# A change to a kernel

A Trainium2 kernel in raw Bass for eight cores. Each change is traced through the code before it is run; then its result is given, and at the end why.

## The inputs

From the reference program:

~~~python
D_MODEL = 1024
BATCH = 4
SEQ = 4096
DEPTH = 1
ATTN_HEADS = 4
ATTN_HEAD_DIM = 64
ATTN_WIDTH = ATTN_HEADS * 2 * ATTN_HEAD_DIM
CONV_WIDTH = D_MODEL // 2
CONV_K = 3
Q_BLOCK = 128
NORM_EPS = 1e-6
LAMBDA_PARAM_STD = 0.1
IN_SPLITS = (
    ATTN_WIDTH,
    ATTN_WIDTH,
    ATTN_WIDTH,
    ATTN_WIDTH,
    CONV_WIDTH,
    CONV_WIDTH,
    CONV_WIDTH,
    CONV_WIDTH,
    D_MODEL,
    D_MODEL,
)
IN_COLS = sum(IN_SPLITS)
kernel_name = "hybrid_diffattn_shortconv_gated_merge"
def setup_inputs(seed: int = 0) -> dict:
    key = jax.random.key(seed)
    ks = jax.random.split(key, 16)
    f32 = jnp.float32
    nrm = lambda k, shape, s: jax.random.normal(k, shape, f32) * s
    return {
        "x": nrm(ks[0], (BATCH, SEQ, D_MODEL), 1.0),
        "w_in": nrm(ks[1], (DEPTH, D_MODEL, IN_COLS), D_MODEL ** -0.5),
        "lambda_q1": nrm(ks[2], (DEPTH, ATTN_HEAD_DIM), LAMBDA_PARAM_STD),
        "lambda_k1": nrm(ks[3], (DEPTH, ATTN_HEAD_DIM), LAMBDA_PARAM_STD),
        "lambda_q2": nrm(ks[4], (DEPTH, ATTN_HEAD_DIM), LAMBDA_PARAM_STD),
        "lambda_k2": nrm(ks[5], (DEPTH, ATTN_HEAD_DIM), LAMBDA_PARAM_STD),
        "subln_gain": 1.0 + nrm(ks[6], (DEPTH, 2 * ATTN_HEAD_DIM), 0.02),
        "conv_w": nrm(ks[7], (DEPTH, CONV_K, CONV_WIDTH), CONV_K ** -0.5),
        "w_attn_o": nrm(ks[8], (DEPTH, ATTN_WIDTH, D_MODEL), ATTN_WIDTH ** -0.5),
        "w_conv_o": nrm(ks[9], (DEPTH, CONV_WIDTH, D_MODEL), CONV_WIDTH ** -0.5),
        "b_merge": nrm(ks[10], (DEPTH, 2 * D_MODEL), 0.01),
        "w_out": nrm(ks[11], (DEPTH, D_MODEL, D_MODEL), D_MODEL ** -0.5),
        "g_pre": 1.0 + nrm(ks[12], (DEPTH, D_MODEL), 0.02),
        "g_post": 1.0 + nrm(ks[13], (DEPTH, D_MODEL), 0.02),
    }
~~~

## The kernel

This version passes the check below. Parts that the changes do not touch are left out, as marked.

~~~python
import contextlib
import math
import ml_dtypes
import numpy as np
import concourse.bass as bass
import concourse.mybir as mybir
from concourse.bass_utils import run_bass_kernel_spmd
F32 = mybir.dt.float32
BF16 = mybir.dt.bfloat16
AF = mybir.ActivationFunctionType
ALU = mybir.AluOpType
D = 1024
KC = 8
# ... lines 14 to 17 left out
LAM_INIT = 0.8 - 0.6 * math.exp(-0.3 * 0)
SLOPES = [2.0 ** (-8.0 * (i + 1) / 4) for i in range(4)]
NPT = 3
NZ = 2
NR = 6
NX, NXN = 6, 4
# ... lines 24 to 36 stand in the diff
BLOCKS.append((2, 0))
NBLK = len(BLOCKS)
def group_units(s):
    def full(j):
        return [(j, [(qb, qb) for qb in range(4)], False)]
    def diag(dl, place=None):
        return [(4 * s + dl, [(qb, qb if place is None else place) for qb in range(dl, 4)], True)]
# ... lines 44 to 50 left out
GROUPS = [(s, h) for one, two in ((3, 0), (2, 1)) for h in range(4) for s in (one, two)]
S_ORDER = [3, 0, 2, 1]
UNITS = []
for g_, (s_, h_) in enumerate(GROUPS):
    gu_ = group_units(s_)
    UNITS += [(g_, s_, h_, u_, k_ == 0, k_ == len(gu_) - 1) for k_, u_ in enumerate(gu_)]
NU = len(UNITS)
NG = len(GROUPS)
# ... lines 59 to 64 stand in the diff
    n, kds = PIECES[p]
    _, s, h, segs, _, _ = UNITS[n]
    at = {}
    for j, cols, _ in segs:
        for qb, cb in cols:
            at[cb] = float(SLOPES[h] * 256.0 * (j - (4 * s + qb if h == 0 else 4 * s + 1.5)))
    runs = []
    for cb in sorted(at):
# ... lines 73 to 79 left out
def av_list(n, kds, masked):
    _, s, h, segs, first, _ = UNITS[n]
    order = []
    for j, cols, dg in segs:
        for k, (qb, cb) in enumerate(cols):
            if (dg and k == 0) == masked:
                order += [(kd, m, qb, cb, j) for kd in kds for m in range(2)]
    if first:
        order.sort(key=lambda x: (2 if x[1] == 0 else 0) + (x[2] == 3) * (1 if x[1] else -1))
    elif h:
        order.sort(key=lambda x: (x[0], x[1]))
    return order
def key_query_steps():
# ... lines 93 to 113 stand in the diff
def deal():
    order = {"pe": [], "act": [], "dve": [], "pool": []}
    clock = {"pe": 0.0, "act": 0.0, "dve": 0.0, "pool": 0.0}
    lag = {"pe": 0.22, "act": 0.13, "dve": 0.13, "pool": 0.15}
    end = {}
    def did(eng, item, cost):
        order[eng].append(item)
        clock[eng] += cost
        end[item] = clock[eng] + lag[eng]
# ... lines 123 to 129 left out
    sides = []
    conv = []
    for q in range(16 + CONV_LAG):
        if q < 16:
            conv += ([("halo", q // 4)] if q % 4 == 0 else []) + [("cc", q // 4, q % 4), ("cx", q // 4, q % 4)]
        if q >= CONV_LAG:
            conv += [("cb", (q - CONV_LAG) // 4, (q - CONV_LAG) % 4), ("zc", (q - CONV_LAG) // 4, (q - CONV_LAG) % 4)]
    kq = [("kq", *x) for x in KQ_LATE]
# ... lines 138 to 144 stand in the diff
    att_done = 0
    vec = []
# ... lines 147 to 175 stand in the diff
            return x
        return None
    while True:
        if (nx["qk"] == len(PIECES) and nx["av"] == len(PIECES) and not avm and len(sides) == NSIDE and cur is None
                and not vec and not pool_q and nx["epi"] == NG and nx["tr"] == NG):
            break
        eng = min(clock, key=lambda k: (clock[k], k))
        now = clock[eng]
        cands = []
        if eng == "pe":
            p = nx["qk"]
            if p < len(PIECES):
                n, kds = PIECES[p]
                prior = []
                for kd in kds:
                    q = p - 1
                    while q >= 0 and kd not in PIECES[q][1]:
                        q -= 1
# ... lines 194 to 200 stand in the diff
            p = nx["av"]
            if p < len(PIECES):
                n = PIECES[p][0]
                g, s, h, segs, first, last = UNITS[n]
                t = when(("exp", p))
                if first and p == PIECES_OF[n][0] and g:
                    t = None if avm or t is None else when(("exp", p), ("epi", g - 1))
                if t is not None:
                    cands.append((t, 2, ("av", p)))
            if avm:
# ... lines 211 to 225 stand in the diff
                PIECES[min(nx["exp"], len(PIECES) - 1)][1][0] - PIECES[min(nx["av"], len(PIECES) - 1)][1][0])
            ahead = side_time / total_side - (att_done / total_att if total_att else 0.0)
            pick = None
            if ready:
                def rank(c):
                    kind = c[2][0]
                    if kind == "qk":
# ... lines 233 to 241 left out
                pick = ready[0][2]
                if pick[0] in ("side", "open") and ahead >= AHEAD_MAX and nx["av"] < len(PIECES):
                    pick = None
            if pick is None:
                times = [c[0] for c in cands if c[0] > now]
                clock["pe"] = max(now + 0.02, min(times + [now + 0.3]))
                continue
# ... lines 249 to 255 stand in the diff
                k = len(av_list(n, kds, False))
                att_done += k / 4.0
                did("pe", pick, 0.0567 * k)
                if n in MASKED and pick[1] == PIECES_OF[n][-1]:
                    avm.append(n)
                if UNITS[n][5] and pick[1] == PIECES_OF[n][-1] and n not in MASKED:
# ... lines 262 to 269 left out
            else:
                if pick[0] == "open":
                    x = pick[1]
                    if x[0] == "kq":
                        kq.pop(0)
                    elif x[0] in ("z", "tr"):
                        nx[x[0]] += 1
                    else:
# ... lines 278 to 283 stand in the diff
                item = ("side", len(sides) - 1, k)
                did("pe", item, cost)
# ... lines 286 to 292 stand in the diff
                    vec.append(("out", len(sides) - 1))
            continue
        if eng == "act":
            p = nx["exp"]
            if p < len(PIECES):
                n = PIECES[p][0]
# ... lines 299 to 329 left out
        if eng == "dve":
            for item in vec:
# ... lines 332 to 380 left out
                elif kind == "tap":
# ... lines 382 to 389 left out
                    cost, rank = (0.49 if k == 2 else 0.75), (1.5 if ("cb", q // 4, q % 4) in sides else TAP_RANK)
                elif kind == "cgate":
                    t = when(("zc_in", item[1]))
# ... lines 393 to 400 stand in the diff
                clock["dve"] = max(now + 0.02, min(times + [now + 0.3]))
                continue
            ready.sort(key=lambda c: c[1])
            item, cost = ready[0][2:]
            vec.remove(item)
            did("dve", item, cost)
# ... lines 407 to 413 stand in the diff
                    end["z_in", x[1]] = end[item]
                    vec.append(("zgain", x[1]))
                elif x[0] == "cx":
                    q = 4 * x[1] + x[2]
                    end["cx_in", q] = end[item]
                    pool_q.append(("halo_in", q))
                    vec += [("tap", q, 2), ("tap", q, 1), ("tap", q, 0)]
                elif x[0] == "zc":
                    q = 4 * x[1] + x[2]
# ... lines 423 to 431 stand in the diff
            elif kind == "ms":
                pool_q.append(("rs", item[1]))
                vec += [("gate", item[1], qb) for qb in range(4)]
            continue
        for item in pool_q:
            if item[0] == "halo_in":
                need, cost = [("cx_in", item[1])], 0.4
                if item[1] >= 2:
                    need.append(("tap", item[1] - 2, 0))
            elif item[0] == "rs":
                need, cost = [("ms", item[1])], 1.25
# ... lines 443 to 449 stand in the diff
            times = [c[0] for c in cands]
            clock["pool"] = max(now + 0.02, min(times + [now + 0.3]))
            continue
        item, cost = ready[0][1:]
        pool_q.remove(item)
# ... lines 455 to 463 stand in the diff
        self.seen = {}
    def wait_ge(self, sem, value):
        if self.seen.get(id(sem), 0) < value:
            self.seen[id(sem)] = value
            self.engine.wait_ge(sem, value)
def build_program():
# ... lines 470 to 485 left out
    fsc_d = din("fsc", [128, 8])
# ... lines 487 to 493 stand in the diff
    mask_rank = {n: k + 1 for k, n in enumerate(MASKED)}
    av_rank, group_rank = {}, {}
    for item in order["pe"]:
        if item[0] in ("av", "avm"):
            av_rank[item] = len(av_rank) + 1
            n_ = PIECES[item[1]][0] if item[0] == "av" else item[1]
# ... lines 500 to 505 stand in the diff
        w_order += [32 + j, 40 + j, ("y", j)]
    with contextlib.ExitStack() as st:
        K = 1024
        ARENA_BYTES = 212736
        arena = st.enter_context(nc.sbuf_tensor("arena", [128, ARENA_BYTES // 2], BF16))
        psum = st.enter_context(nc.psum_tensor("psum", [128, 8, 512], F32))
        def reg(off, nbytes, dt):
            assert off + nbytes <= ARENA_BYTES, (off, nbytes)
            a = arena[:, off // 2:(off + nbytes) // 2]
            return a.bitcast(F32) if dt == F32 else a
        def bank(b):
            return psum[:, b, :]
# ... lines 518 to 520 left out
        def take(n):
            nonlocal o
            r = o
            o += (n + 63) // 64 * 64
            return r
# ... lines 526 to 567 left out
        wk = [reg(take(2 * K), 2 * K, BF16).rearrange("p (a b) -> p a b", a=KC) for _ in range(4)]
        wq = [reg(take(2 * K), 2 * K, BF16).rearrange("p (a b) -> p a b", a=KC) for _ in range(4)]
# ... lines 570 to 573 left out
        ring = [reg(a, 2 * K, BF16).rearrange("p (a b) -> p a b", a=KC) for a in [take(2 * K) for _ in range(4)] + late_ring]
        wz_off = take(8 * K)
        wz = reg(wz_off, 8 * K, BF16).rearrange("p (a b) -> p a b", a=KC)
        sz_off = take(4 * K)
        sz = [reg(sz_off + i * 2 * K, 2 * K, F32).rearrange("p (b n) -> p b n", b=4) for i in range(2)]
        gconvT = reg(take(16 * K), 16 * K, BF16).rearrange("p (c t) -> p c t", c=4)
        side_off = o
        ccs = reg(take(2 * K), 2 * K, F32)
        prod = [reg(take(2112), 2080, F32).rearrange("p (b n) -> p b n", b=4) for _ in range(2)]
# ... lines 583 to 588 stand in the diff
        tmp = [reg(v_off + 16 * K + i * 2 * K, 2 * K, F32) for i in range(8)]
        assert side_off + NOS * 4 * K <= ARENA_BYTES
# ... lines 591 to 614 left out
        d_x = [sem(f"x_landed{b}") for b in range(NX)]
# ... lines 616 to 623 left out
        d_ring = [sem(f"ring_landed{i}") for i in range(NR)]
# ... lines 625 to 649 left out
        s_prob = sem("probabilities_stored")
# ... lines 651 to 657 left out
        s_full = sem("side_tile_full")
        s_out = sem("side_tile_taken")
        s_tanh = sem("side_tanh")
# ... lines 661 to 692 left out
        def oacc(m, qb):
            bk, k = (4 + m, qb) if qb < 3 else (6, m)
# ... lines 695 to 699 left out
        def sync_program(engine):
            sp = Once(engine)
            def x_load(n):
# ... lines 703 to 706 left out
                engine.dma_start(out=xring[n % NX][0:rows_of(n), :], in_=x_source(n)).then_inc(d_x[n % NX], 16)
# ... lines 708 to 734 left out
            sp.wait_ge(s_out, NSIDE)
# ... lines 736 to 748 left out
        def tensor_program(engine):
# ... lines 750 to 755 left out
            def transposes(n):
                if n >= NBLK:
                    return
                rows, nb, bk = rows_of(n), n % NXN, n % 2
# ... lines 760 to 767 left out
            def values(n):
                kd, i = BLOCKS[n]
                pe.wait_ge(s_ht, n + 1)
                if n >= 2:
                    pe.wait_ge(s_v, n - 1)
                for kc in range(KC):
                    pe.wait_ge(d_wv[kc // 2], 16)
                    h = hTo[:, kc, i * 128:(i + 1) * 128] if kd == 0 else hTp[(i // 4) % 2][:, kc, (i % 4) * 128:(i % 4 + 1) * 128]
# ... lines 776 to 782 stand in the diff
            tile = 0
            for n in range(NBLK):
                if n < EARLY:
                    values(n)
# ... lines 787 to 791 left out
                for what, kd, t, h in KQ_STEPS[n]:
# ... lines 793 to 796 left out
                    pe.wait_ge((d_wk if what == "k" else d_wq)[h], 16)
# ... lines 798 to 804 left out
            pe.wait_ge(s_kq, len(KQ_EARLY))
            def scores(p):
# ... lines 807 to 813 stand in the diff
                    while q >= 0 and kd not in PIECES[q][1]:
                        q -= 1
                    if q >= 0:
                        pe.wait_ge(s_prob, q + 1)
                    for j, cols, _ in segs:
# ... lines 819 to 826 left out
            def products(n, kds, masked):
# ... lines 828 to 832 left out
                for kd, m, qb, cb, j in av_list(n, kds, masked):
                    acc, bk = oacc(m, qb)
                    if opened.get(bk) != g and g:
                        pe.wait_ge(s_epi, 8 * (g - 1) + {5: 5, 6: 7, 4: 8}[bk])
                    mm = engine.matmul(acc, lhsT=PT[n % NPT][:, 2 * kd + m, cb * 128:(cb + 1) * 128], rhs=V[:, kd * 16 + j, h, :],
                                       start=(opened.get(bk) != g), stop=last, skip_group_check=True)
                    opened[bk] = g
# ... lines 840 to 849 stand in the diff
                    pe.wait_ge(d_wz, 16)
                    qb = k // 2
                    for kc in range(4 * (k % 2), 4 * (k % 2) + 4):
                        i0 = (4 * s + qb) * 128
# ... lines 854 to 860 stand in the diff
                                           start=(k == 0 and kc == 0), stop=(kc == KC - 1), skip_group_check=True)
                elif x[0] == "tr":
                    g = x[1]
                    pe.wait_ge(s_gate, 4 * g + 4)
                    for qb in range(4):
# ... lines 866 to 872 stand in the diff
                    mm.then_inc(s_full, 1)
            for item in order["pe"]:
                if item[0] == "qk":
                    scores(item[1])
                elif item[0] == "av":
                    n, kds = PIECES[item[1]]
                    pe.wait_ge(s_prob, item[1] + 1)
                    products(n, kds, False)
                elif item[0] == "avm":
                    products(item[1], (0, 1), True)
                else:
# ... lines 884 to 897 stand in the diff
                    mm.then_inc(s_gatemm, 1)
                pe.wait_ge(d_ring[(w + 2) % NR], ring_landed(w + 2))
                for br, half in ((0, gattnT), (1, gconvT)):
                    if m >= 2:
                        pe.wait_ge(s_mprod, 2 * (m - 2) + br + 1)
                    if m < 4:
                        if br == 0:
# ... lines 905 to 912 stand in the diff
                    mm.then_inc(s_branch, 1)
            pe.wait_ge(d_wo, 16)
            for n in range(NB):
                i = OUT[n]
                b0 = 2 * (n % 4)
                pe.wait_ge(s_y, 4 * (KC - 1) + S_ORDER.index(i // 4) + 1)
# ... lines 919 to 928 left out
        def scalar_program(engine):
            act = Once(engine)
            def statistics(n):
# ... lines 932 to 934 left out
                act.wait_ge(d_x[b], x_landed(n))
# ... lines 936 to 939 left out
                engine.activation(out=sd0[0:rows, n:n + 1], in_=ss0[0:rows, n:n + 1], func=AF.Sqrt, bias=S_EPSD[0:rows, :],
                                  scale=1.0 / D).then_inc(s_root, 1)
# ... lines 942 to 944 left out
            for n in range(NBLK):
# ... lines 946 to 953 left out
                for what, kd, t, h in KQ_STEPS[n]:
                    act.wait_ge(s_kqmm, tile + 1)
                    engine.copy(out=kq_dst(what, kd, t, h), in_=bank(4 + tile % 4)).then_inc(s_kq, 1)
                    tile += 1
            def exponentials(p):
# ... lines 959 to 965 left out
                ins.then_inc(s_prob, 1)
            def side_tanh(i):
                x = SIDES[i]
                slot = tanh_slot(x)
                users = [k for k in tanh_tiles if k < i and tanh_slot(SIDES[k]) == slot]
                if users:
                    y = SIDES[users[-1]]
                    if y[0] == "z":
                        act.wait_ge(s_out, users[-1] + 1)
# ... lines 975 to 981 stand in the diff
                else:
                    side_tanh(item[1])
            for m in range(NM):
                j = m // 4
                for br in range(2):
                    act.wait_ge(s_gatemm, 2 * m + br + 1)
# ... lines 988 to 990 left out
                    engine.activation(out=tmp[u], in_=bank(4 * (m % 2) + br), func=AF.Tanh, scale=0.5,
                                      bias=bm[:, 8 * br + j:8 * br + j + 1]).then_inc(s_mtanh, 1)
            def out_root(n):
                act.wait_ge(s_eps4, 1)
                engine.activation(out=sdf[:, n:n + 1], in_=ssf[:, n:n + 1], func=AF.Sqrt, bias=S_EPSD, scale=1.0 / D).then_inc(s_oroot, 1)
            for n in range(NB - 1):
                b0 = 2 * (n % 4)
# ... lines 998 to 1003 left out
            b0 = 2 * (n % 4)
# ... lines 1005 to 1013 left out
        def vector_program(engine):
            ve = Once(engine)
            engine.memset(att_t[0:1, 0:128], 1.0).then_inc(s_onerow, 1)
            for half in range(2):
                ve.wait_ge(s_grow, half + 1)
                engine.tensor_copy(out=gpre[:, half * 512:(half + 1) * 512], in_=bank(6 + half)).then_inc(s_gpre, 1)
# ... lines 1020 to 1031 left out
            def store_block(n):
# ... lines 1033 to 1037 left out
                elif kd == 1:
                    dst = hTp[(i // 4) % 2][:, :, (i % 4) * 128:(i % 4 + 1) * 128]
                    if i >= 8:
                        ve.wait_ge(s_kqmm, max(k for k, x in enumerate(KQ_EARLY) if x[0] == "k" and x[1:3] == (1, i // 4 - 2)) + 1)
# ... lines 1042 to 1084 left out
            def mask_diagonals(n):
# ... lines 1086 to 1092 left out
                    mv = mask.unsqueeze(2).broadcast_to([128, 4, w, 128])
                ve.wait_ge(s_prob, PIECES_OF[n][-1] + 1)
# ... lines 1095 to 1101 stand in the diff
                elif x[0] == "z":
                    g = x[1]
                    ve.wait_ge(s_tanh, tanh_rank[i])
                    if g >= NZ:
                        ve.wait_ge(s_gate, 4 * (g - NZ) + 4)
                    engine.scalar_tensor_tensor(out=sz[g % NZ].rearrange("p b n -> p (b n)"), in0=tt[tanh_slot(x)], scalar=1.0, in1=bank(bk),
                                                op0=ALU.add, op1=ALU.mult).then_inc(s_out, 1)
                elif x[0] == "halo":
                    if x[1]:
                        ve.wait_ge(s_halo, 4 * x[1])
                    engine.tensor_copy(out=hcc, in_=bank(bk)[:, 0:32]).then_inc(s_hcopy, 1)
                    ve.wait_ge(s_hcopy, x[1] + 1)
                    engine.tensor_tensor(out=hpair, in0=bank(bk)[:, 32:64].rearrange("p (b n) -> p b n", b=NB),
                                         in1=hcc.rearrange("p (b n) -> p b n", b=NB), op=ALU.mult).then_inc(s_out, 1)
                elif x[0] == "tr":
                    s, h = GROUPS[x[1]]
                    engine.tensor_copy(out=gattnT[:, h, s * 512:(s + 1) * 512], in_=bank_bf16(bk)[:, 0:512]).then_inc(s_out, 1)
                else:
# ... lines 1120 to 1122 left out
                    if x[0] == "cc":
                        engine.tensor_copy(out=ccs, in_=bank(bk)).then_inc(s_out, 1)
                    elif x[0] == "cx":
                        ve.wait_ge(s_out, side_at["cc", c, t] + 1)
                        if q >= 2:
                            ve.wait_ge(s_tap, 3 * (q - 2) + 3)
                        engine.tensor_tensor(out=prod[b][:, :, 2:130], in0=bank(bk).rearrange("p (b n) -> p b n", b=4),
                                             in1=ccs.rearrange("p (b n) -> p b n", b=4), op=ALU.mult).then_inc(s_out, 1)
                    elif x[0] == "cb":
                        ve.wait_ge(s_tap, 3 * q + 3)
                        engine.tensor_tensor(out=utf, in0=bank(bk), in1=utf, op=ALU.mult).then_inc(s_out, 1)
                    else:
                        ve.wait_ge(s_tanh, tanh_rank[i])
                        ve.wait_ge(s_out, side_at["cb", c, t] + 1)
                        if q >= 2:
                            ve.wait_ge(s_cgate, q - 1)
                        engine.tensor_tensor(out=zr[b], in0=bank(bk), in1=utf, op=ALU.mult).then_inc(s_out, 1)
            def tap(q, k):
                c, t = q // 4, q % 4
                b = t % 2
                if k == 2:
                    ve.wait_ge(s_out, side_at["cx", c, t] + 1)
                    if q >= 2:
                        ve.wait_ge(s_out, side_at["zc", (q - 2) // 4, (q - 2) % 4] + 1)
# ... lines 1147 to 1153 left out
            def conv_gate(q):
                c, t = q // 4, q % 4
                ve.wait_ge(s_out, side_at["zc", c, t] + 1)
                engine.scalar_tensor_tensor(out=gconvT[:, c, t * 512:(t + 1) * 512], in0=tt[tanh_slot(("zc", c, t))], scalar=1.0, in1=zr[t % 2],
                                            op0=ALU.add, op1=ALU.mult).then_inc(s_cgate, 1)
# ... lines 1159 to 1194 left out
            def head_gate(g, qb):
# ... lines 1196 to 1198 left out
                if g >= 2:
                    ve.wait_ge(s_full, side_at["tr", g - 2] + 1)
                engine.scalar_tensor_tensor(out=gat[ob][:, qb, :], in0=oraw[ob][:, qb, :], scalar=S_RS[ob][:, qb:qb + 1],
                                            in1=sz[g % NZ][:, qb, :], op0=ALU.mult, op1=ALU.mult).then_inc(s_gate, 1)
            def z_gain(g):
                ve.wait_ge(s_out, side_at["z", g] + 1)
                gv = gainb.unsqueeze(1).broadcast_to([128, 4, 128])
                engine.tensor_tensor(out=sz[g % NZ], in0=sz[g % NZ], in1=gv, op=ALU.mult).then_inc(s_zgain, 1)
# ... lines 1207 to 1225 left out
            for m in range(NM):
                for br in range(2):
                    u = (2 * m + br) % 8
                    ve.wait_ge(s_mtanh, 2 * m + br + 1)
                    ve.wait_ge(s_branch, 2 * m + br + 1)
# ... lines 1231 to 1233 left out
            for n in range(NB - 1):
                b, b0 = n % NOS, 2 * (n % 4)
# ... lines 1236 to 1248 left out
            b, b0 = n % NOS, 2 * (n % 4)
            ve.wait_ge(d_out[b], 16 * (n // NOS))
            for half in range(2):
                cols = slice(half * 512, half * 512 + 512)
                ve.wait_ge(s_osq, n + half + 1)
                engine.tensor_tensor(out=ostage[b][:, cols], in0=bank(b0 + half), in1=gpost[:, cols], op=ALU.mult).then_inc(s_tail, 1)
# ... lines 1255 to 1264 left out
        def gpsimd_program(engine):
            po = Once(engine)
            engine.memset(S_EPSD, EPS).then_inc(s_eps, 1)
            engine.memset(S_NEGH, -0.5).then_inc(s_eps, 1)
            for q in range(4):
                engine.dma_start(out=wv[q], in_=w_wide[0][:, q * 1024:(q + 1) * 1024].rearrange("p (a b) -> p a b", a=2)).then_inc(d_wv[q], 16)
# ... lines 1271 to 1278 stand in the diff
                engine.tensor_copy(out=V[:, kd * 16:kd * 16 + 16, :, 128:130],
                                   in_=fone[:, kd * 8:kd * 8 + 8].rearrange("p (h e) -> p h e", h=4).unsqueeze(1).broadcast_to(
                                       [128, 16, 4, 2])).then_inc(s_ones, 1)
            po.wait_ge(s_normed, NBLK)
            engine.dma_start(out=wz, in_=w_wide[1].rearrange("p (a b) -> p a b", a=KC)).then_inc(d_wz, 16)
            def weight(w):
                src = w_order[w]
                src = w_y[src[1]] if isinstance(src, tuple) else w_chunk[src]
                engine.dma_start(out=ring[w % NR], in_=src.rearrange("p (a b) -> p a b", a=KC)).then_inc(d_ring[w % NR], 16)
            for w in range(4):
                weight(w)
            po.wait_ge(s_vmm, 2 * NB)
            for w in range(4, 6):
                weight(w)
            for item in order["pool"]:
                if item[0] == "halo_in":
                    q = item[1]
                    c, t = q // 4, q % 4
                    po.wait_ge(s_out, side_at["halo", c] + 1)
                    if q >= 2:
                        po.wait_ge(s_tap, 3 * (q - 2) + 3)
                    engine.tensor_copy(out=prod[t % 2][:, :, 0:2], in_=hpair[:, 4 * t:4 * t + 4, :]).then_inc(s_halo, 1)
                elif item[0] == "rs":
                    g = item[1]
                    ob = g % 2
                    po.wait_ge(s_ms, 2 * g + 2)
                    if g >= 2:
                        po.wait_ge(s_gate, 4 * (g - 2) + 4)
                    engine.tensor_tensor(out=S_RS[ob], in0=S_MS[ob], in1=S_NEGH, op=ALU.pow).then_inc(s_rs, 1)
                    po.wait_ge(s_rs, 2 * g + 1)
# ... lines 1309 to 1316 stand in the diff
            for m in range(NM):
                j, t = m // 4, S_ORDER[m % 4]
                u = (2 * m) % 8
# ... lines 1320 to 1326 stand in the diff
            engine.memset(S_EPSD, 4.0 * EPS).then_inc(s_eps4, 1)
            for n in range(NB - 2):
                b = n % NOS
                po.wait_ge(d_xres[b], 16 * (n // NOS + 1))
                po.wait_ge(s_oscale, n + 1)
                engine.tensor_tensor(out=ostage[b], in0=ostage[b], in1=xres[b], op=ALU.add).then_inc(s_oadd, 1)
        with nc.Block() as block:
            @block.sync
            def _(engine):
                sync_program(engine)
            @block.scalar
            def _(engine):
                scalar_program(engine)
            @block.tensor
            def _(engine):
                tensor_program(engine)
            @block.vector
            def _(engine):
                vector_program(engine)
            @block.gpsimd
            def _(engine):
# ... lines 1348 to 1393 left out
        per_r.append((mask, f.reshape(128, 8), np.ascontiguousarray(np.stack([hi, lo], axis=3).reshape(128, 16))))
# ... lines 1395 to 1404 left out
        in_maps.append(dict(x_perm=x_perm, x_halo=x_halo.reshape(32, D), mask=per_r[r][0], fsc=per_r[r][1], fone=per_r[r][2],
                            **shared))
# ... lines 1407 to 1413 left out
~~~

## The check

Each version is built for the chip and then run in the instruction-level simulator with its race detector on. The run must end, and the outputs must be finite and agree with the reference within bounds. A version can fail by a data race, a semaphore race, a deadlock, NaN or inf, wrong values, a read of memory that it has not written, or a refusal by the build. The simulator fills memory that was never written with NaN and refuses most reads of bytes that still belong to an earlier tile.

## Change 1, to the kernel above

~~~diff
--- before.py
+++ after.py
@@ -24,13 +24,14 @@
 NOS = 4
 EARLY = 10
 PIECE_KDS = ((0,), (1,))
-KQ_FIRST = True
 Z_AHEAD = 0
 PACE = 0.3
-BACKLOG = 3.5
+BACKLOG = 3
 AHEAD_MAX = 0.5
 CONV_LAG = 1
 TAP_RANK = 5
+WHOLE_OF = (1, 1)
+KQ_QUOTA = 0.85
 BLOCKS = []
 for t_ in range(4):
     BLOCKS += [(0, 4 * t_ + d_) for d_ in range(4)] + [(1, 4 * t_ + d_) for d_ in range(4)]
@@ -59,6 +60,8 @@
 PIECES = [(n, kds) for n in range(NU) for kds in PIECE_KDS]
 PIECES_OF = [[p for p, (n, _) in enumerate(PIECES) if n == u] for u in range(NU)]
 MASKED = [n for n in range(NU) if any(dg for _, _, dg in UNITS[n][3])]
+def whole(n):
+    return n % WHOLE_OF[1] < WHOLE_OF[0]
 def ncols(n):
     return sum(len(cols) for _, cols, _ in UNITS[n][3])
 def exp_calls(p):
@@ -93,21 +96,29 @@
     waiting, steps, quota = [], [[] for _ in range(NBLK)], 0.0
     for n in range(NBLK):
         kd, i = BLOCKS[n]
-        quota += 0.0 if n < 4 else 1.0 if kd == 1 else 2.0
+        quota += 0.0 if n < 4 else KQ_QUOTA
         while quota >= 1.0 and waiting and n < NBLK - 1:
             quota -= 1.0
             steps[n].append(waiting.pop(0))
         if kd == 2:
-            waiting.sort(key=lambda x: (x[3], x[0] != "q"))
-            while waiting[0][3] == 0:
-                steps[n].append(waiting.pop(0))
+            steps[n] += waiting
         elif i % 4 == 3:
-            waiting += [("k", kd, i // 4, h) for h in range(4)]
-            if kd == 1:
-                waiting += [("q", 0, i // 4, h) for h in range(4)]
-    return steps, waiting
-KQ_STEPS, KQ_LATE = key_query_steps()
+            t = i // 4
+            if kd == 0:
+                waiting.append(("k", 0, t, 0))
+            else:
+                waiting += [("k", 1, t, h) for h in range(4) if t < 3 or h == 0] + [("q", 0, t, 0)]
+    return steps
+def late_tiles():
+    out = []
+    for h in range(1, 4):
+        out += [("k", 1, 3, h)] + [("k", 0, t, h) for t in range(4)] + [("q", 0, t, h) for t in S_ORDER]
+    return out
+KQ_STEPS, KQ_LATE = key_query_steps(), late_tiles()
 KQ_EARLY = [x for step in KQ_STEPS for x in step]
+KQ_RING = {("k", 2): 0, ("q", 2): 1, ("k", 3): 2, ("q", 3): 3}
+CONV_W = 4
+MERGE_W = 20
 SIDE_STEPS = {"kq": 8, "z": 8, "halo": 2, "cc": 8, "cx": 8, "cb": 8, "zc": 8, "tr": 1}
 SIDE_MM = {"kq": 0.2155, "z": 0.228, "halo": 0.22, "cc": 0.2155, "cx": 0.2155, "cb": 0.2155, "zc": 0.2155, "tr": 0.23}
 NSIDE = len(KQ_LATE) + 2 * NG + 4 + 4 * 16
@@ -138,7 +149,8 @@
     nx = {"qk": 0, "av": 0, "exp": 0, "z": 0, "tr": 0, "mask": 0, "epi": 0, "w": 0, "conv": 0}
     avm = []
     cur = None
-    bank_free = 0.0
+    bank_free = {7: 0.0}
+    banks = []
     total_side = sum(SIDE_STEPS[x[0]] * SIDE_MM[x[0]] for x in kq + conv) + NG * (1.83 + 0.23)
     total_att = sum(ncols(n) for n in range(NU))
     side_time = 0.0
@@ -147,29 +159,30 @@
     tanhs = []
     pool_q = []
     wneed = {"cc": 0, "cx": 1, "cb": 2, "zc": 3}
-    for w in range(6):
-        end["w", w] = -20.0
-    nx["w"] = 6
+    for w in range(NR):
+        end["w", w] = 7.0 + w
+    end["wz"] = 6.0
     def av_of_unit(n):
         out = [("av", p) for p in PIECES_OF[n]]
         return out + ([("avm", n)] if n in MASKED else [])
     def side_pick(now):
         g = UNITS[min(PIECES[min(nx["qk"], len(PIECES) - 1)][0], NU - 1)][0]
-        if kq and KQ_FIRST:
-            return kq[0]
         if nx["tr"] < NG and all(("gate", nx["tr"], qb) in end for qb in range(4)) and end["gate", nx["tr"], 3] <= now + 0.1:
             return ("tr", nx["tr"])
         z = nx["z"]
-        if z < NG and (z <= g + Z_AHEAD) and (z < NZ or ("gate", z - NZ, 3) in end):
+        if z < NG and (z <= g + Z_AHEAD) and (z < NZ or ("gate", z - NZ, 3) in end) and now >= end["wz"]:
             return ("z", z)
+        if kq:
+            w = KQ_RING.get((kq[0][1], kq[0][4]))
+            return kq[0] if w is None or end["w", w] <= now else None
         if nx["conv"] < len(conv):
             x = conv[nx["conv"]]
             if x[0] == "halo":
                 if x[1] and ("halo_in", 4 * x[1] - 1) not in end:
                     return None
-                ws = (4 * x[1], 4 * x[1] + 1)
+                ws = (CONV_W + 4 * x[1], CONV_W + 4 * x[1] + 1)
             else:
-                ws = (4 * x[1] + wneed[x[0]],)
+                ws = (CONV_W + 4 * x[1] + wneed[x[0]],)
             t = when(*[("w", w) for w in ws])
             if t is None or t > now:
                 return None
@@ -194,7 +207,9 @@
                     if q >= 0:
                         prior.append(("exp", q))
                 _, s, h, segs, first, last = UNITS[n]
-                late = [x for x in KQ_LATE if x[3] == h]
+                if p == PIECES_OF[n][0] and len(PIECES_OF[n]) == 2 and p and whole(n):
+                    prior.append(("exp", p - 1))
+                late = [x for x in KQ_LATE if x[3] == h and (x[0] == "k" or x[2] == s)]
                 t = when(*prior, *[("sideout", "kq", *x) for x in late])
                 if t is not None:
                     cands.append((t, 0, ("qk", p)))
@@ -211,15 +226,16 @@
                 t = when(("mask", avm[0]))
                 if t is not None:
                     cands.append((t, 1.5, ("avm", avm[0])))
-            x = None
+            if len(bank_free) == 1 and nx["exp"] == len(PIECES):
+                bank_free.update({b: end["exp", len(PIECES) - 1] for b in range(4)})
             if cur is not None:
                 cands.append((0.0, 1, ("side",)))
-            elif now >= bank_free:
+            elif now >= min(bank_free.values()):
                 x = side_pick(now)
                 if x is not None:
                     cands.append((0.0, 1, ("open", x)))
-            elif bank_free < 1e8:
-                cands.append((bank_free, 9, None))
+            elif min(bank_free.values()) < 1e8:
+                cands.append((min(bank_free.values()), 9, None))
             ready = [c for c in cands if c[0] <= now and c[2]]
             backlog = sum(len(av_list(*PIECES[p], False)) for p in range(nx["av"], nx["exp"]) if end["exp", p] <= now) / 8.0
             slack = (PIECES[min(nx["exp"], len(PIECES) - 1)][0] - PIECES[min(nx["av"], len(PIECES) - 1)][0]) + 0.5 * (
@@ -249,7 +265,8 @@
             if pick[0] == "qk":
                 n, kds = PIECES[pick[1]]
                 nx["qk"] += 1
-                did("pe", pick, len(kds) * (0.04 + 0.0535 * ncols(n)))
+                mode = 0.0 if order["pe"] and order["pe"][-1][0] == "qk" else 0.21
+                did("pe", pick, mode + len(kds) * 0.0535 * ncols(n))
             elif pick[0] == "av":
                 n, kds = PIECES[pick[1]]
                 nx["av"] += 1
@@ -278,6 +295,8 @@
                         nx["conv"] += 1
                     cur = [x, 0]
                     sides.append(x)
+                    banks.append(min(bank_free, key=lambda b: (bank_free[b], -b)))
+                    bank_free[banks[-1]] = 1e9
                 x, k = cur
                 cost = SIDE_MM[x[0]]
                 side_time += cost
@@ -286,7 +305,6 @@
                 cur[1] += 1
                 if cur[1] == SIDE_STEPS[x[0]]:
                     cur = None
-                    bank_free = 1e9
                     end["full", len(sides) - 1] = end[item]
                     if x[0] in ("z", "zc"):
                         tanhs.append(len(sides) - 1)
@@ -393,8 +411,10 @@
                     cost, rank = 0.7, 5
                 if t is not None:
                     cands.append((t, rank, item, cost))
-            first_out = [x for x in vec if x[0] == "out"]
-            cands = [c for c in cands if c[2][0] != "out" or c[2] == first_out[0]]
+            heads = {}
+            for x in vec:
+                heads.setdefault(x[0], x)
+            cands = [c for c in cands if c[2] == heads[c[2][0]]]
             ready = [c for c in cands if c[0] <= now]
             if not ready:
                 times = [c[0] for c in cands]
@@ -407,7 +427,7 @@
             kind = item[0]
             if kind == "out":
                 x = sides[item[1]]
-                bank_free = end[item]
+                bank_free[banks[item[1]]] = end[item]
                 if x[0] == "kq":
                     end[("sideout", *x)] = end[item]
                 elif x[0] == "z":
@@ -423,9 +443,9 @@
                     end["zc_in", q] = end[item]
                     vec.append(("cgate", q))
                 if x[0] in wneed and x[2] == 3:
-                    w = 4 * x[1] + wneed[x[0]] + 6
-                    if w < 24:
-                        pool_q.append(("w", w))
+                    pool_q.append(("w", CONV_W + 4 * x[1] + wneed[x[0]] + NR))
+                if x[0] == "kq" and x[4] > 1 and x == ("kq", *[y for y in KQ_LATE if (y[0], y[3]) == (x[1], x[4])][-1]):
+                    pool_q.append(("w", KQ_RING[x[1], x[4]] + NR))
             elif kind == "epi":
                 vec += [("sq", item[1], qb) for qb in range(4)] + [("ms", item[1])]
                 nx["epi"] += 1
@@ -443,7 +463,7 @@
             else:
                 need, cost = [], 0.6
             t = when(*need)
-            if t is not None:
+            if t is not None and item == [x for x in pool_q if x[0] == item[0]][0]:
                 cands.append((t, item, cost))
         ready = [c for c in cands if c[0] <= now]
         if not ready:
@@ -455,9 +475,9 @@
         did("pool", item, cost)
         if item[0] == "w":
             end[item] += 7.0
-    return order, sides, clock
+    return order, sides, banks
 def tanh_slot(x):
-    return x[1] % 2 if x[0] == "z" else x[2] % 2
+    return 2 + x[1] % 2 if x[0] == "z" else x[2] % 2
 class Once:
     def __init__(self, engine):
         self.engine = engine
@@ -487,7 +507,7 @@
     fone_d = din("fone", [128, 16], BF16)
     w_y = din("w_y", [KC, 128, KC * 128])
     out_own = nc.dram_tensor("out_own", [NOWN, D], F32, kind="ExternalOutput").ap()
-    order, SIDES, _ = deal()
+    order, SIDES, SIDE_BANK = deal()
     side_at = {x: i for i, x in enumerate(SIDES)}
     tanh_tiles = [i for i, x in enumerate(SIDES) if x[0] in ("z", "zc")]
     tanh_rank = {i: k + 1 for k, i in enumerate(tanh_tiles)}
@@ -500,6 +520,8 @@
             group_rank[UNITS[n_][0]] = len(av_rank)
     unit_rank = [max([av_rank["av", p] for p in PIECES_OF[n]] + ([av_rank["avm", n]] if n in MASKED else [])) for n in range(NU)]
     w_order = []
+    for h in (2, 3):
+        w_order += [4 + h, h]
     for c in range(4):
         w_order += [20 + c, 24 + c, 16 + c, 28 + c]
     for j in range(KC):
@@ -583,6 +605,7 @@
         ut = [reg(take(2 * K), 2 * K, F32).rearrange("p (b n) -> p b n", b=4) for _ in range(2)]
         tt = [reg(take(2 * K), 2 * K, F32) for _ in range(2)]
         zr = [reg(take(2 * K), 2 * K, F32) for _ in range(2)]
+        tt += [reg(take(2 * K), 2 * K, F32) for _ in range(2)]
         assert o <= ARENA_BYTES, o
         yT = reg(kt_off, 32 * K, BF16).rearrange("p (j t) -> p j t", j=KC)
         wo = reg(v_off, 16 * K, BF16).rearrange("p (j n) -> p j n", j=KC)
@@ -776,7 +799,10 @@
                     mm = engine.matmul(bank(2 + n % 2), lhsT=h, rhs=wv[kc // 2][:, kc % 2, :], start=(kc == 0), stop=(kc == KC - 1))
                 mm.then_inc(s_vmm, 1)
             def kq_step(what, kd, t, h, bk, kc):
-                w = wk[h] if what == "k" else wq[h]
+                if (what, h) in KQ_RING and (what, kd, t, h) in KQ_LATE:
+                    w = ring[KQ_RING[what, h]]
+                else:
+                    w = wk[h] if what == "k" else wq[h]
                 rhs = hTo[:, kc, t * 512:(t + 1) * 512] if kd == 0 else hTp[t % 2][:, kc, :]
                 return engine.matmul(bank(bk), lhsT=w[:, kc, :], rhs=rhs, start=(kc == 0), stop=(kc == KC - 1))
             transposes(0)
@@ -807,7 +833,7 @@
                 n, kds = PIECES[p]
                 _, s, h, segs, _, _ = UNITS[n]
                 for what, kd, t, hh in KQ_LATE:
-                    if hh == h:
+                    if hh == h and (what == "k" or t == s):
                         pe.wait_ge(s_out, side_at["kq", what, kd, t, hh] + 1)
                 for kd in kds:
                     q = p - 1
@@ -840,10 +866,16 @@
                 mm.then_inc(s_av, 1)
             def side_step(i, k):
                 x = SIDES[i]
-                bk = 7
-                if k == 0 and i:
-                    pe.wait_ge(s_out, i)
+                bk = SIDE_BANK[i]
+                if k == 0:
+                    earlier = [j for j in range(i) if SIDE_BANK[j] == bk]
+                    if earlier:
+                        pe.wait_ge(s_out, earlier[-1] + 1)
+                    elif bk < 4:
+                        pe.wait_ge(s_prob, len(PIECES))
                 if x[0] == "kq":
+                    if (x[1], x[4]) in KQ_RING:
+                        pe.wait_ge(d_ring[KQ_RING[x[1], x[4]]], 16)
                     mm = kq_step(*x[1:], bk, k)
                 elif x[0] == "z":
                     s, h = GROUPS[x[1]]
@@ -854,7 +886,7 @@
                         mm = engine.matmul(bank(bk)[:, qb * 128:(qb + 1) * 128], lhsT=hTo[:, kc, i0:i0 + 128], rhs=wz[:, kc, h * 128:(h + 1) * 128],
                                            start=(qb == 0 and kc == 0), stop=(kc == KC - 1), skip_group_check=True)
                 elif x[0] == "halo":
-                    w = 4 * x[1] + k
+                    w = CONV_W + 4 * x[1] + k
                     pe.wait_ge(d_ring[w % NR], ring_landed(w))
                     for kc in range(KC):
                         mm = engine.matmul(bank(bk)[:, 32 * k:32 * k + 32], lhsT=ring[w % NR][:, kc, :], rhs=hTh[:, kc, :],
@@ -866,7 +898,7 @@
                         mm = engine.transpose(bank_bf16(bk)[:, qb * 128:(qb + 1) * 128], gat[g % 2][:, qb, :], identb)
                 else:
                     c, t = x[1:]
-                    w = 4 * c + ("cc", "cx", "cb", "zc").index(x[0])
+                    w = CONV_W + 4 * c + ("cc", "cx", "cb", "zc").index(x[0])
                     pe.wait_ge(d_ring[w % NR], ring_landed(w))
                     mm = engine.matmul(bank(bk), lhsT=ring[w % NR][:, k, :], rhs=hTo[:, k, t * 512:(t + 1) * 512], start=(k == 0), stop=(k == KC - 1))
                 if k == SIDE_STEPS[x[0]] - 1:
@@ -884,14 +916,19 @@
                     side_step(*item[1:])
             pe.wait_ge(s_prob, len(PIECES))
             pe.wait_ge(s_epi, 8 * NG)
+            def side_taken(bk):
+                if bk in SIDE_BANK:
+                    pe.wait_ge(s_out, max(i for i, b in enumerate(SIDE_BANK) if b == bk) + 1)
             for m in range(NM):
                 j, t = m // 4, S_ORDER[m % 4]
                 b0 = 4 * (m % 2)
-                w = 16 + 3 * j
+                w = MERGE_W + 3 * j
                 if m >= 2:
                     pe.wait_ge(s_mtanh, 2 * (m - 2) + 2)
                 for br in range(2):
                     pe.wait_ge(d_ring[(w + br) % NR], ring_landed(w + br))
+                    if m < 2:
+                        side_taken(b0 + br)
                     for kc in range(KC):
                         mm = engine.matmul(bank(b0 + br), lhsT=ring[(w + br) % NR][:, kc, :], rhs=hTo[:, kc, t * 512:(t + 1) * 512],
                                            start=(kc == 0), stop=(kc == KC - 1))
@@ -905,8 +942,8 @@
                             pe.wait_ge(s_out, max(side_at["tr", g] for g in range(NG) if GROUPS[g][0] == t) + 1)
                         else:
                             pe.wait_ge(s_cgate, 12 + t + 1)
-                    if m == 1 and br == 1:
-                        pe.wait_ge(s_out, NSIDE)
+                    if m < 2:
+                        side_taken(b0 + 2 + br)
                     for c in range(4):
                         mm = engine.matmul(bank(b0 + 2 + br), lhsT=ring[(w + 2) % NR][:, 4 * br + c, :], rhs=half[:, c, t * 512:(t + 1) * 512],
                                            start=(c == 0), stop=(c == 3))
@@ -975,7 +1012,7 @@
                     else:
                         act.wait_ge(s_cgate, 4 * y[1] + y[2] + 1)
                 act.wait_ge(s_full, i + 1)
-                engine.activation(out=tt[slot], in_=bank(7), func=AF.Tanh, scale=0.5).then_inc(s_tanh, 1)
+                engine.activation(out=tt[slot], in_=bank(SIDE_BANK[i]), func=AF.Tanh, scale=0.5).then_inc(s_tanh, 1)
             for item in order["act"]:
                 if item[0] == "exp":
                     exponentials(item[1])
@@ -1095,7 +1132,7 @@
                 engine.tensor_tensor(out=pv, in0=pv, in1=mv, op=ALU.min).then_inc(s_mask, 1)
             def take_side(i):
                 x = SIDES[i]
-                bk = 7
+                bk = SIDE_BANK[i]
                 ve.wait_ge(s_full, i + 1)
                 if x[0] == "kq":
                     engine.tensor_copy(out=kq_dst(*x[1:]), in_=bank(bk)).then_inc(s_out, 1)
@@ -1271,8 +1308,8 @@
             for h in range(4):
                 po.wait_ge(d_x[2 + h], 16)
                 engine.dma_start(out=wk[h], in_=w_chunk[4 + h].rearrange("p (a b) -> p a b", a=KC)).then_inc(d_wk[h], 16)
-            for h in range(4):
-                po.wait_ge(d_x[h], 32)
+            for h in range(2):
+                po.wait_ge(d_x[2 * h], 32)
                 engine.dma_start(out=wq[h], in_=w_chunk[h].rearrange("p (a b) -> p a b", a=KC)).then_inc(d_wq[h], 16)
             po.wait_ge(d_const, 96)
             for kd in range(2):
@@ -1309,8 +1346,12 @@
                     engine.tensor_tensor(out=S_RS[ob], in0=S_RS[ob], in1=S_R[ob][:, 0:4], op=ALU.mult).then_inc(s_rs, 1)
                 else:
                     w = item[1]
-                    c, k = (w - NR) // 4, (w - NR) % 4
-                    po.wait_ge(s_full, side_at[("cc", "cx", "cb", "zc")[k], c, 3] + 1)
+                    if w - NR < CONV_W:
+                        last_tile = [i for i, x in enumerate(SIDES) if x[0] == "kq" and KQ_RING.get((x[1], x[4])) == w - NR][-1]
+                        po.wait_ge(s_full, last_tile + 1)
+                    else:
+                        c, k = (w - NR - CONV_W) // 4, (w - NR) % 4
+                        po.wait_ge(s_full, side_at[("cc", "cx", "cb", "zc")[k], c, 3] + 1)
                     weight(w)
             po.wait_ge(s_av, len(av_rank))
             engine.dma_start(out=wo, in_=wo_r.rearrange("p (j n) -> p j n", j=KC)).then_inc(d_wo, 16)
@@ -1320,7 +1361,7 @@
                 po.wait_ge(s_mprod, 2 * m + 2)
                 engine.tensor_tensor(out=yT[:, j, t * 512:(t + 1) * 512], in0=tmp[u], in1=tmp[u + 1], op=ALU.add).then_inc(s_y, 1)
                 if m % 4 == 3:
-                    for w in range(16 + 3 * j + NR, 16 + 3 * j + NR + 3):
+                    for w in range(MERGE_W + 3 * j + NR, MERGE_W + 3 * j + NR + 3):
                         if w < len(w_order):
                             po.wait_ge(s_branch, 2 * m + 2)
                             weight(w)
~~~

### Trace

1. The hunks in order.
- Constants: KQ_FIRST goes, BACKLOG is 3, WHOLE_OF and KQ_QUOTA are new.
- `key_query_steps`, `late_tiles`: new split of k/q tiles into early and late; KQ_RING, CONV_W=4, MERGE_W=20.
- `deal()`: bank_free becomes a dict over bank 7 and later 0–3, a `banks` list, z/tr before kq, head-of-kind filters, new `w` items.
- `tanh_slot`: z uses tt[2..3], zc tt[0..1]; `tt` grows by 4 KiB.
- w_order: four k/q chunks in front.
- `kq_step`: late h=2,3 tiles read ring slots 0–3.
- `scores`: waits for q only where t == s.
- `side_step`, `side_tanh`, `take_side`: bank from SIDE_BANK; ring waits shifted.
- Merge: `side_taken`, MERGE_W.
- Pool: wq loaded only for h=0,1; ring refill waits; merge refill indices.

2. Early split by hand. At n=3, k(0,0,0) waits. Quota from n=4: n=5 holds 1.70 and pops it. At n=7 five items join (k(1,0,0..3), q(0,0,0)); n=8 holds 3.25 and pops three, n=9 pops k(1,0,3), n=11 pops q. For t=1, n=16 holds 4.05 and pops the four k(1,1,*), n=18 pops q. For t=2, n=24 pops four, n=25 q. n=32 adds k(1,3,0) and q(0,3,0). The early list has 4 + 13 + 4 = 21 tiles, late has 3·9 = 27, total 48 as required. NSIDE uses len(KQ_LATE), so it follows.

3. Does hTp get overwritten too early or block for ever? `if i >= 8:` waits for s_kqmm of the last early k(1, i//4-2). Block (1,8) is n=20 and k(1,0,*) is done at step 9; block (1,12) is n=28 and k(1,1,*) ends at step 16. No cycle, and t=3 (hTp[1]) is not overwritten by a later block in the printed code. Whether hTp's bytes are shared with another buffer is in left-out lines.

4. Ring indices. w_order: 0..3 = chunks 6, 2, 7, 3, that is k2, q2, k3, q3, which matches KQ_RING. Conv c=0 is w=4..7, slots 4, 5, 0, 1. Refills: w=6 into slot 0 waits s_full of the last k tile of h=2, (k,0,3,2). For w=10 (c=0,k=0): `(w - NR - CONV_W) // 4` = 0, `(w - NR) % 4` = 0, slot 4, which held w=4. Last conv refill is 4+12+3+6 = 25, slot 1. Merge starts at w=20; the first merge refill is 26, slot 2, which held 20, after s_branch. Total 4+16+24 = 44 entries, with `if w < len(w_order)`. Could a kq wait of 16 be met by a refill? A refill follows the last reader's s_full, and the reader's wait precedes that, so no.

5. Order of s_out and s_full. Only one side tile is `cur` at a time, and "out" stays FIFO through `heads`. So `s_out >= i + 1` still means tile i is taken.

6. Banks 0–3. They enter bank_free only when nx["exp"] == len(PIECES); the first use on PE waits `pe.wait_ge(s_prob, len(PIECES))`, so ACT has read all scores. All qk items precede in PE order, so that wait can be met. A later use waits for the last tile's s_out on the same bank. Tanh reads the bank, and DVE's take waits s_tanh before it reads, so ACT and DVE do not share a bank at once. Bank 7's first use follows the PE wait on s_kq for all early tiles.

7. Merge banks: m=0 writes 0–3, m=1 writes 4–7; `side_taken(b0 + br)` and `side_taken(b0 + 2 + br)` cover each bank, bank 7 at m=1, br=1. Banks 4–6 rest on s_epi = 8·NG. Closed.

8. tt slots: g%2+2 for z, t%2 for zc. In side_tanh, users are filtered by slot, so a z's predecessor is a z (s_out) and a zc's a zc (s_cgate). Closed. The arena sum cannot be formed; growth is 4 KiB and the assert stands.

9. Scores: k tiles of the head, all j, are awaited; q only for t == s. Group (s,h) reads queries of block s only. Closed.

10. Weights. wk[h] and wq[h] are written by Pool DMAs that increment d_wk[h], d_wq[h]. Who reads wq[2], wq[3], no longer loaded? q tiles of h=2,3 are all late and go to the ring. wk[2], wk[3] are read by early k(1,0..2,h), which wait `(d_wk if what == "k" else d_wq)[h]`. So no unwritten read there.

11. Who reads wq[1]? late_tiles gives ("q",0,t,1) for t in S_ORDER. KQ_RING has no ("q",1), so kq_step takes `wq[h]` = wq[1]. What orders it? The early wait on d_wq[h] fires only for tiles in KQ_STEPS, whose q tiles are all h=0 (step 2). So PE waits d_wq[0] only. In side_step the only wait of the kq branch is `if (x[1], x[4]) in KQ_RING: pe.wait_ge(d_ring[...], 16)`, which skips ("q",1). No printed line waits d_wq[1].

12. In the old code, was that covered? Old steps appended q(0,t,h) for all four h at the end of each partner group and popped one or two per block, so q tiles of t=0 with h=1 were early and PE waited d_wq[1] there. The change removed that cover. For wk[1] the cover remains through early k(1,0,1).

13. Does something else order it? By deal, z(0) comes ahead of kq once now ≥ 6.0. q(0,3,1) is the sixth late tile, after five of 8·0.2155 = 1.72 µs, so at least 8.6 µs; z(0) opens first and PE waits d_wz, a later Pool DMA. The Trainium skill's DMA page says that on SWDGE all 16 engines post a strongly ordered increment after earlier writes of that engine, so on the chip the data has in all likelihood landed by then. The same page states, though, that two DMAs through one engine are not ordered and that the ordering a kernel author has is the DMA's own completion semaphore. No semaphore edge runs from the wq[1] write to PE's read. Pool's later waits do not include d_wq either. Lines 750–755 and 798–804 are left out; the verdict rests on the printed ones.

14. Values: in time the load precedes the read by far, so the numbers would be right; the fault is an unordered write/read pair, not NaN.

15. Weighing. Rings, banks, slots and refills close. The one open access is matmul on wq[1] after a DMA nobody awaits, present on every schedule. A race detector that follows semaphores should report it at the first late q tile of head 1. Only credit for queue order between Pool DMAs would let it pass. The forecast is a data race.

Verdict before the run: it fails with a data race (chance of passing: 27 in 100).

### Result

The version passed the check. It also gave the right result on a Trainium2 chip.

## Why change 1 passed

A near version failed with a data race:

~~~text
RaceCondition: Single-core race (core 0)
WRITE(arena) without proper synchronization with prior op READ(arena) which is DVE instruction #274, but this WRITE is only synchronized with DVE instructions through #273.
[cut]
~~~

From that version to this one:

~~~diff
--- before.py
+++ after.py
@@ -412,6 +412,8 @@
                 if t is not None:
                     cands.append((t, rank, item, cost))
-            first_out = [x for x in vec if x[0] == "out"]
-            cands = [c for c in cands if c[2][0] != "out" or c[2] == first_out[0]]
+            heads = {}
+            for x in vec:
+                heads.setdefault(x[0], x)
+            cands = [c for c in cands if c[2] == heads[c[2][0]]]
             ready = [c for c in cands if c[0] <= now]
             if not ready:
@@ -462,5 +464,5 @@
                 need, cost = [], 0.6
             t = when(*need)
-            if t is not None:
+            if t is not None and item == [x for x in pool_q if x[0] == item[0]][0]:
                 cands.append((t, item, cost))
         ready = [c for c in cands if c[0] <= now]
~~~

The change is safe only if each engine emits items of one kind in the order in which counts were assigned. Waits name counts, not instructions: `halo_in` waits `po.wait_ge(s_tap, 3 * (q - 2) + 3)` before it rewrites `prod`, and a later zc waits `ve.wait_ge(s_cgate, q - 1)` before it rewrites `zr`. The vector list is sorted by rank among ready items, so the old filter, which held only `"out"` items to first-in-first-out, let a later tap overtake an earlier one. The count is then met by the wrong instruction.

`heads.setdefault(x[0], x)` with `c[2] == heads[c[2][0]]` admits only the oldest item of each kind. The near version lacks that. The second hunk holds the Pool list to the same rule; the message counts DVE instructions, so the first hunk is the one it points to. Its message says a write to arena is ordered with DVE through #273 while the reader is #274: one instruction short, as an overtaking would leave it. The writer and the kind are not named; a tap with the Pool copy into `prod` is one likely pair. The kernel before the change also lacked the filter; likely its simulated schedule produced no harmful overtaking (not shown).

The rule, cumulative counts being valid only in issue order, comes from the code; the message agrees.

The trace in hindsight. Step 13 went wrong. It found that PE passes `pe.wait_ge(d_wz, 16)` before the first read of `wq[1]`, then set this aside. `wz` goes out on the Pool queue after `wq[1]`; the DMA page says all 16 SWDGE engines post the increment, each landing only after every earlier write of that engine. So 16 on d_wz covers `wq[1]` on the chip. The "not ordered" passage quoted against it concerns a later DMA reading an earlier one's bytes, not this wait. Whether the detector credits d_wz by the same rule is inferred from the pass.

The z tile does come first: it needs `now >= end["wz"]`, 6.0, while five late tiles take at least 8.6 µs and q(0,3,1) is sixth.

Step 5 quoted `heads` only for `"out"` items, which `first_out` already kept in order. It never asked about taps, whose counts in `s_tap` needed the new line. Step 15's certainty on every schedule falls with step 13.

To carry over. When a generated schedule feeds semaphore counts, check that items of each counted kind keep first-in-first-out order on their engine. Before calling an unawaited SWDGE load a race, check whether the reader waits in full on a later SWDGE load from the same queue.
